# A change to a kernel

A Trainium2 kernel in raw Bass. Each change is traced through the code before it is run; then its result is given, and at the end why.

## The inputs

From the reference program:

~~~python
D_MODEL = 1024
BATCH = 1
SEQ = 1024
DEPTH = 2
DEC_BATCH = 8
DEC_SEQ = 1
PAST_LEN = 2048
PAGE_SIZE = 128
N_AB = (DEPTH + 1) // 2
N_C = DEPTH // 2
D_A = D_MODEL // 2
DK_A = 128
H_A = D_A // DK_A
DV_A = D_A // H_A
CHUNK_A = 64
D_B = D_MODEL // 2
HD_B = 64
H_B = D_B // HD_B
N_KV_B = 2
REP_B = H_B // N_KV_B
CMP_BLOCK = 32
CMP_STRIDE = 16
CMP_HIDDEN = 2 * HD_B
SEL_BLOCK = 64
N_SEL = 16
N_LOCAL = 2
WINDOW = 512
WIN_BLOCK = 128
QB_SEL = 64
D_C = D_MODEL
CHUNK_C = 128
G_C = 8
GC_DIM = D_C // G_C
D_FF = 4 * D_MODEL
A_COLS = 4 * D_A
KV_COLS = 2 * N_KV_B * HD_B
B_COLS = D_B + 3 * KV_COLS + 3 * H_B
AB_COLS = A_COLS + B_COLS
ATT_SCALE = HD_B ** -0.5
EPS = 1e-6
BIG = 1e6
kernel_name = "hgrn2_nsa_gmlp_hybrid_step"
_drawn_inputs = setup_inputs
def setup_inputs(seed: int = 0) -> dict:
    key = jax.random.key(seed)
    ks = jax.random.split(key, 32)
    nrm = lambda k, shape, scale: jax.random.normal(k, shape, jnp.float32) * scale
    n_pages = PAST_LEN // PAGE_SIZE
    n_pool = (DEC_BATCH * n_pages * 5) // 4
    w_buf = min(WINDOW, PAST_LEN)
    page_table = jax.random.permutation(ks[0], n_pool)[:DEC_BATCH * n_pages].reshape(DEC_BATCH, n_pages).astype(jnp.int32)
    return {
        "x_prompt": nrm(ks[1], (BATCH, SEQ, D_MODEL), 1.0),
        "x_sample": nrm(ks[2], (DEC_BATCH, DEC_SEQ, D_MODEL), 1.0),
        "cache_cmp_kv": nrm(ks[3], (N_AB, n_pool, PAGE_SIZE, 2, N_KV_B, HD_B), 1.0),
        "cache_sel_kv": nrm(ks[4], (N_AB, n_pool, PAGE_SIZE, 2, N_KV_B, HD_B), 1.0),
        "state_win_kv": nrm(ks[5], (N_AB, DEC_BATCH, w_buf, 2, N_KV_B, HD_B), 1.0),
        "state_hgrn": nrm(ks[6], (N_AB, DEC_BATCH, H_A, DK_A, DV_A), 0.5),
        "page_table": page_table,
        "norm_mix": 1.0 + nrm(ks[7], (DEPTH, D_MODEL), 0.1),
        "norm_ffn": 1.0 + nrm(ks[8], (DEPTH, D_MODEL), 0.1),
        "norm_final": 1.0 + nrm(ks[9], (D_MODEL,), 0.1),
        "w_in_ab": nrm(ks[10], (N_AB, D_MODEL, AB_COLS), D_MODEL ** -0.5),
        "w_out_ab": nrm(ks[11], (N_AB, D_A + D_B, D_MODEL), (D_A + D_B) ** -0.5),
        "hgrn_lower_bounds": nrm(ks[12], (N_AB, D_A), 0.5),
        "hgrn_norm": 1.0 + nrm(ks[13], (N_AB, DV_A), 0.1),
        "cmp_pe": nrm(ks[14], (N_AB, 2, CMP_BLOCK, HD_B), 0.1),
        "cmp_w1": nrm(ks[15], (N_AB, 2, CMP_BLOCK * HD_B, CMP_HIDDEN), (CMP_BLOCK * HD_B) ** -0.5),
        "cmp_w2": nrm(ks[16], (N_AB, 2, CMP_HIDDEN, HD_B), CMP_HIDDEN ** -0.5),
        "w_in_c": nrm(ks[17], (N_C, D_MODEL, 2 * D_C), D_MODEL ** -0.5),
        "ln_c_g": 1.0 + nrm(ks[18], (N_C, D_C), 0.1),
        "ln_c_b": nrm(ks[19], (N_C, D_C), 0.1),
        "w_s": nrm(ks[20], (N_C, G_C, CHUNK_C, CHUNK_C), CHUNK_C ** -0.5),
        "b_s": 1.0 + nrm(ks[21], (N_C, G_C, CHUNK_C), 0.1),
        "w_out_c": nrm(ks[22], (N_C, D_C, D_MODEL), D_C ** -0.5),
        "w_ffn1": nrm(ks[23], (DEPTH, D_MODEL, D_FF), D_MODEL ** -0.5),
        "w_ffn2": nrm(ks[24], (DEPTH, D_FF, D_MODEL), D_FF ** -0.5),
    }
def setup_inputs(seed=0):
    import zlib
    import numpy as np
    out = dict(_drawn_inputs(seed))
    spreads = {}
    factors = {}
    for name, (base, spread) in spreads.items():
        noise = np.random.default_rng([zlib.crc32(name.encode()), seed]).standard_normal(out[name].shape)
        drawn = base * np.exp(spread * noise) if base else spread * noise
        out[name] = __import__('jax').numpy.asarray(drawn.astype(out[name].dtype))
    for name, factor in factors.items():
        out[name] = (out[name] * factor).astype(out[name].dtype)
    return out
~~~

## The kernel

This version passes the check below. Parts that the changes do not touch are left out, as marked.

~~~python
from contextlib import ExitStack
import concourse.bass as bass
from concourse import mybir
F32 = mybir.dt.float32
F32R = mybir.dt.float32r
BF16 = mybir.dt.bfloat16
I32 = mybir.dt.int32
U8 = mybir.dt.uint8
ALU = mybir.AluOpType
ACT = mybir.ActivationFunctionType
AX = mybir.AxisListType
P = 128
D = 1024
SEQ = 1024
NB = 8
T = SEQ + NB
TC = T // 3
KT = D // P
NT = SEQ // P
# ... lines 20 to 23 left out
NCMP_P = 63
# ... lines 25 to 29 left out
def build(nc, x_prompt, x_sample, cache_cmp, cache_sel, state_win, state_hgrn, page_table,
# ... lines 31 to 35 left out
    with ctx:
        A = KT * T * 4
        base = (nc.sbuf_base + 31) // 32 * 32
        R_H = base
        R_X = R_H + A
        R_W = R_X + 2 * A
        R_G = R_W + 2 * 4 * UNIT + 4 * 8 * UNIT
        R_C = R_G + 2 * A
        def at(name, off, shape, dt=F32):
            return nc.alloc_sbuf_tensor_at(name, shape, dt, offset=off)
# ... lines 46 to 57 left out
        psum = ctx.enter_context(nc.psum_tensor("psum", [P, 8, 512], F32))
# ... lines 59 to 76 left out
        xhi = at("xhi", R_X, [P, KT, T], F32R)
        xlo = at("xlo", R_X + A, [P, KT, T], F32R)
# ... lines 79 to 111 left out
        uT = at("uT", R_G, [P, KT, T])
        vC = at("vC", R_G + A, [P, NT, D])
        lng = at("lng", R_H, [P, D])
        lnb = at("lnb", R_H + 4096, [P, D])
        ws_raw = at("ws_raw", R_H + 8192, [P, 8, P])
        wsT = at("wsT", R_H + 12288, [P, 8, P])
        bsb = at("bsb", R_H + 16384, [P, 8, P])
        vCs = at("vCs", R_H + 20480, [NB, D])
        ws00 = at("ws00", R_H + 24576, [NB, 8])
# ... lines 121 to 126 stand in the diff
        s_const = sem("const_ready")
        s_gain = sem("gains_landed")
        X_PARTS = ((0, 2), (2, 5), (5, KT))
        s_x = [sem(f"tokens_landed_or_hidden_spilled{part}") for part in range(3)]
        s_xT = sem("token_transposes")
# ... lines 132 to 135 left out
        unit_done = sem("unit_done")
# ... lines 137 to 146 left out
        x_free = sem("operand_tile_free")
# ... lines 148 to 151 left out
        dve_c = sem("dve_chain")
# ... lines 153 to 155 left out
        def link(eng, ins):
            s, k = (dve_c, "dve") if eng == "dve" else (act_c, "act")
            chain[k] += 1
            ins.then_inc(s, 1)
            return s, chain[k]
# ... lines 161 to 164 left out
        phases = {}
# ... lines 166 to 169 left out
        for name, n in (("ab_t", 16), ("ab_n", 10), ("ab_out", 8), ("ffn0", 2), ("c_v", 8), ("c_u", 8), ("c_out", 8), ("ffn1", 2)):
            plan(name, n)
        def wcols(w, c0, width):
            return w.rearrange("(k p) n -> p k n", p=P)[:, :, c0:c0 + width]
        def sp_units(sp, first, sources, rows=8):
# ... lines 175 to 184 left out
        def sp_ffn(sp, layer, first):
            w1 = w_ffn1[layer].rearrange("(k p) n -> p k n", p=P)
            w2 = w_ffn2[layer].rearrange("(k p) n -> p k n", p=P)
            def fast_unit(u):
                if u <= 2:
                    if u == 1:
                        sp.wait_ge(w_ready, first + 2)
                    else:
                        sp.wait_ge(unit_done, first - 1)
# ... lines 194 to 225 left out
            def part_back(x):
                c, o = divmod(x, 7)
                slot = x % 6
# ... lines 229 to 239 left out
                sp.dma_start(part_raw[slot][:, :, :], a_spill[o].rearrange("p (h t) -> p h t", h=2) if c == 7 else b_spill[c, o])\
# ... lines 241 to 317 left out
        def pool_out(pool, layer, first):
# ... lines 319 to 358 left out
            if layer:
# ... lines 360 to 364 left out
                pool.wait_ge(v_pool, pool_at(layer, "scaled"))
                pool.tensor_tensor(row, row, hT[:, KT - 1, :], ALU.add).then_inc(v_pool, 1)
        def pool_split(pool, first, count):
            def unit(u, o):
                s, r = u % 4, u % 2
                pool.wait_ge(w_landed[r], o * 8 + 16 * (u // 2 + 1))
                if u >= 4:
                    pool.wait_ge(unit_done, o + (u - 3))
                raw = wraw[:, r, :]
                pool.tensor_tensor(whl[:, s, 0, :], raw, zeroc[:, 0:1].to_broadcast([P, UNIT]),
                                   ALU.add).then_inc(w_hi, 1)
                pool.wait_ge(w_hi, o + (u + 1))
                pool.tensor_tensor(whl[:, s, 1, :], raw, whl[:, s, 0, :].bitcast(F32),
                                   ALU.subtract).then_inc(w_ready, 1)
            start = first
            while start < min(4, first + count):
                unit(start, 0)
                start += 1
            n = (first + count - start) // 4
            if n:
                with pool.Fori(0, n) as i:
                    for j in range(4):
                        unit(start + j, i * 4)
# ... lines 388 to 395 stand in the diff
                    w = whl[:, slot, wh, k * stride + c0:k * stride + c0 + P]
                    for c in range(3):
                        last = pe.matmul(psum[:, 3 * bset + c, 0:TC], w,
                                         rhs[ah][:, k0 + k, c * TC:(c + 1) * TC],
                                         start=(k == 0 and n == 0), stop=(k == kn - 1 and n == 2))
                if release and k < kn - 1:
                    last.then_inc(release, 1)
            last.then_inc(inc, 1)
# ... lines 404 to 411 left out
        def t_product_pair(pe, slot, rhs, inc, tiles, inside, freed=None, passes=PASSES, halves=False):
# ... lines 413 to 416 left out
            for k, b in steps:
                if b == 0:
                    if k in inside:
                        inside[k]()
                    pe.wait_ge(tiles[0], tiles[1] + (k + 1))
# ... lines 422 to 425 left out
                for n, (wh, ah) in enumerate(passes):
                    for c in range(3):
                        last = pe.matmul(bank_of(3 * b + c), whl[:, slot + b, wh, k * P:(k + 1) * P],
                                         cut(rhs[ah], k, c),
                                         start=(k == 0 and n == 0), stop=(k == KT - 1 and n == 2))
                if k == KT - 1:
                    last.then_inc(inc, 1)
        def n_product(pe, slot, bank, tile, inc, n_inc):
            lo, m = tile * P, (P if tile < NT else NB)
            for k in range(KT):
                for n, (wh, ah) in enumerate(PASSES):
                    w = whl[:, slot:slot + 2, wh, k * P:(k + 1) * P]
                    last = pe.matmul(psum[0:m, bank, 0:256].rearrange("m (a b) -> m a b", a=2),
                                     (xhi, xlo)[ah][:, k, lo:lo + m], w,
                                     start=(k == 0 and n == 0), stop=(k == KT - 1 and n == 2))
            last.then_inc(inc, n_inc)
        def n_products_by_k(pe, slot, inc, tiles, inside):
            for k, t0, t1 in [(k, t0, t0 + 3) for t0 in (0, 3) for k in range(4)] + [(k, 0, 6) for k in range(4, KT)]:
                if k == 5:
                    inside()
                pe.wait_ge(tiles[0], tiles[1] + (k + 1))
                if k == 0:
                    pe.wait_ge(f_h, 7 + t0 // 3 + F0)
                for t in range(t0, t1):
                    for n, (wh, ah) in enumerate(PASSES):
                        last = pe.matmul(psum[:, t, 0:256].rearrange("m (a b) -> m a b", a=2),
                                         (xhi, xlo)[ah][:, k, t * P:(t + 1) * P],
                                         whl[:, slot:slot + 2, wh, k * P:(k + 1) * P],
                                         start=(k == 0 and n == 0), stop=(k == KT - 1 and n == 2))
                    if k == KT - 1:
                        last.then_inc(inc, 1)
        def act_high(act, n, h_wait, x_free, k0=0, k1=KT):
            for k in range(k0, k1):
                h_wait(act, k)
                if k == 0 and x_free:
                    act.wait_ge(unit_done, x_free)
                act.activation(xhi[:, k, :], hT[:, k, :], ACT.Copy, scale=gains[:, n, k:k + 1]).then_inc(n_hi, 1)
        def act_high_behind(act, n, h_wait, last_unit):
# ... lines 464 to 470 stand in the diff
        def dve_low(dve, n, k):
            dve.wait_ge(n_hi, 8 * n + k + 1)
            dve.scalar_tensor_tensor(xlo[:, k, :], hT[:, k, :], gains[:, n, k:k + 1], xhi[:, k, :].bitcast(F32),
                                     ALU.mult, ALU.subtract).then_inc(n_lo, 1)
        def norm_tiles(n):
            return (acc, sqb) if n == 2 else (acc_mlp, sqb_mlp)
        def act_squares(act, n, k0, k1, h_wait):
            for k in range(k0, k1):
# ... lines 479 to 485 left out
        def pool_adds(pool, n, k0, k1):
            for k in range(k0, k1):
# ... lines 488 to 492 left out
        def pool_norm_units(pool, n, first):
            pool_adds(pool, n, 1, 5)
            pool_split(pool, first, 1)
            pool_adds(pool, n, 5, 6)
            pool_split(pool, first + 1, 1)
# ... lines 498 to 517 left out
        def pe_square_sums_sample(pe, layer):
            pe.wait_ge(n_acc, 7 * (2 * layer + 1))
            pe.matmul(psum[:, 6, 0:NB], ones[:, :], acc_mlp[:, SEQ:T], start=True, stop=True).then_inc(n_ss, 1)
# ... lines 521 to 525 left out
        def dve_factor_sample(dve, layer, dst):
            dve.wait_ge(n_ss, layer + 1)
            dve.tensor_scalar(dst[:, SEQ:T], psum[:, 6, 0:NB], 1.0 / D, EPS, ALU.mult, ALU.add).then_inc(n_ms, 1)
        def dve_factor_squared(dve, layer, dst):
            dve.wait_ge(n_sum, 2 * layer + 1)
            dve.tensor_scalar(dst[:, 0:SEQ].rearrange("p (a t) -> p a t", a=2), psum[:, 6:8, :], 1.0 / D, EPS,
# ... lines 532 to 542 left out
        def act_spread(act, i, dst):
            act.wait_ge(n_b, 2 * i + 1)
            act.activation(dst[:, 0:SEQ].rearrange("p (a t) -> p a t", a=2), psum[:, 6:8, :], ACT.Copy).then_inc(n_R0, 1)
            act.wait_ge(n_b, 2 * i + 2)
            act.activation(dst[:, SEQ:T], psum[:, 6, 0:NB], ACT.Copy).then_inc(n_R, 1)
# ... lines 548 to 583 left out
        def act_mlp():
# ... lines 585 to 587 left out
            for u in range(1, 16):
                for i in range(4 if u == 1 else 0, 7):
                    order += {0: [f"copy1_{u}"], 2: [f"relu_{u}", f"square_{u}"], 3: [f"copy5_{u}"]}.get(i, [])
# ... lines 591 to 601 left out
        def dve_mlp():
# ... lines 603 to 611 left out
            for j in range(49):
# ... lines 613 to 616 left out
                order += {47: ["g49", "g50"], 48: ["g52"]}.get(j, [f"g{j + 2}"])
# ... lines 618 to 623 left out
        def pool_mlp():
            order = [f"{u}.{x}" for u in range(1, 16) for x in (POOL_UNIT if u > 1 else POOL_FIRST)]
            order += [f"c{c}.{x}" for c in range(7) for x in POOL_OUT]
            return order + [f"plain{q}" for q in range(8)] + ["scaled", "with_residual"]
# ... lines 628 to 635 left out
        def fast_weights(first, u, i, x):
            place_ = (7 * (u - 1) + i) % 6
            slot = (first + (3, 0, 1)[place_ // 2]) % 4
            off = 512 * (place_ % 2)
            return whl[:, slot, x, off:off + 512].rearrange("p (k m) -> p k m", k=4)
# ... lines 641 to 656 left out
        def out_block(first, c, i, g):
            if i == 4:
                return second_sum(g)
            k0, odd = {0: (0, 0), 1: (2, 1), 2: (2, 0), 3: (0, 1), 5: (2, 0), 6: (0, 0)}[i]
            return out_raw(first, c, g)[:, :, :].rearrange("p k (a b m) -> p k a b m", a=2, b=2)[:, k0:k0 + 2, :, odd, :]
        def out_entry(c, i, g):
            return 14 * c + 2 * ORDER.index(i) + g
        def ring_place(first, n, x):
            n = 2 if n == 105 else (n + 3) % 6
            slot = (first + (3, 0, 1)[n // 2]) % 4
            off = 512 * (n % 2)
            return whl[:, slot, x, off:off + 512]
# ... lines 669 to 703 left out
        def fast_operand(i, x):
            if i in (0, 2, 5):
                k0, h = ((0, 0), None, (4, 0), None, None, (4, 1))[i]
# ... lines 707 to 801 left out
        def act_ffn(act, layer, first, behind=None):
            gain = gains[:, 2 * layer + 1, :]
            def high(u, i):
                if u > 15:
                    return
                raw = raw_unit(first, u)
                x = (raw[:, 0:4, 0:P], raw[:, 4:8, P:2 * P], raw[:, 4:8, 0:P], raw[:, 4:8, P:2 * P],
                     raw[:, 0:4, 0:P], raw[:, 4:8, 0:P], raw[:, 0:4, P:2 * P])[i]
                n = 7 * (u - 1) + i
                if i < 3:
                    act.wait_ge(m_rows[(u - 1) % 2], CACHE_ROWS[(u - 1) % 2] + 16 * ((16 if u % 2 else 15) * layer + (u - 1) // 2 + 1))
                else:
                    act.wait_ge(v_pool, pool_at(layer, f"{u}." + ("s1", "s2", "s4", "s3")[i - 3]))
                if n < 6:
                    act.wait_ge(unit_done, first + n // 2)
                else:
                    act.wait_ge(v_done, 309 * layer + n - 5)
                act.activation(fast_weights(first, u, i, 0), x, ACT.Copy).then_inc(sA, 1)
            def sums_high(x, after):
                act.wait_ge(sD, dve_at(layer, after))
                act.activation(shi[:, x, :, :], ssum[:, x, :, :], ACT.Copy).then_inc(sA, 1)
            def first_relu(m):
                act.wait_ge(unit_done, first + 2)
# ... lines 825 to 838 left out
            def out_high(n):
# ... lines 840 to 856 left out
                act.activation(out_weights(first, n, 0), x, ACT.Copy).then_inc(sA, 1)
            def part_high(x):
                act.wait_ge(s_wr[x % 4], part_landed(layer, x))
                act.activation(part_hi[x % 6][:, :, :], part_raw[x % 6][:, :, :], ACT.Copy).then_inc(sA, 1)
            for k in range(4):
                act.activation(ssum[:, S_T1, k, :], hT[:, k, 0:HT], ACT.Copy, scale=gain[:, k:k + 1]).then_inc(sA, 1)
# ... lines 863 to 868 left out
            for k in range(4):
                act.activation(ssum[:, S_T3, k, :], hT[:, k, HT:T], ACT.Copy, scale=gain[:, k:k + 1]).then_inc(sA, 1)
            high(1, 2)
            def copy_first(u):
# ... lines 873 to 875 left out
                act.activation(quarters(copy1), two_banks(banks_of(u)[0]), ACT.Copy).then_inc(sA, 1)
# ... lines 877 to 882 left out
            def copy_fourth(u):
# ... lines 884 to 886 left out
                act.activation(quarters(copy5), two_banks(banks_of(u)[3]), ACT.Copy).then_inc(sA, 1)
# ... lines 888 to 893 left out
            high(1, 4)
# ... lines 895 to 897 left out
            high(1, 5)
            copy_fourth(1)
            high(1, 6)
            for i in range(3):
                high(2, i)
            for u in range(1, 16):
                for i in range(4 if u == 1 else 0, 7):
# ... lines 905 to 911 left out
                    high(ahead // 7 + 1, ahead % 7)
# ... lines 913 to 933 left out
        def dve_ffn(dve, layer, first, behind=None):
# ... lines 935 to 937 left out
            def operand_sum(x, k0, dst, minus):
                for k in range(4):
                    dve.scalar_tensor_tensor(ssum[:, dst, k, :], x[:, k, :], gain[:, k0 + k:k0 + k + 1], ssum[:, minus, k, :],
# ... lines 941 to 1024 left out
            for j in range(49):
# ... lines 1026 to 1038 left out
                for x in {47: (49, 50), 48: (52,)}.get(j, (j + 2,)):
# ... lines 1040 to 1066 left out
        c_vn = sem("gmlp_v_normed")
        c_st = sem("gmlp_stats")
        c_sd = sem("gmlp_std")
        c_us = sem("gmlp_u_scaled")
        c_u = sem("gmlp_u_gelu")
        c_mix = sem("gmlp_mixed")
        c_y = sem("gmlp_y")
        c_hi = sem("gmlp_hi")
        c_lo = sem("gmlp_lo")
        c_res = sem("gmlp_residual")
        c_mw = sem("gmlp_mix_weights_ready")
        def sp_gmlp(sp):
# ... lines 1079 to 1085 left out
            sp.dma_start(bsb[:, :, :].rearrange("p g t -> p (g t)"),
# ... lines 1087 to 1093 left out
            pool.affine_select(out=ws_raw[:, :, :], in_=ws_raw[:, :, :], compare_op=ALU.is_ge, fill=0.0,
                               base=0, pattern=[[0, 8], [-1, P]], channel_multiplier=1)\
                .then_inc(c_tril, 1)
        def pool_gmlp_low(pool):
            for g in range(8):
                pool.wait_ge(c_hi, g + 1)
# ... lines 1100 to 1105 stand in the diff
                if pair == 0:
                    n_products_by_k(pe, u % 4, part_done, (n_lo, 8 * 2), lambda: pe_sums(pe, 2))
                if pair == 1:
                    pe_spread(pe, 1)
                for t in range(0 if pair else 6, NT + 1):
# ... lines 1111 to 1115 left out
                    n_product(pe, u % 4, n % 6, t, part_done if t < NT else unit_done,
                              1 if t < NT else 2)
            for k in range(KT):
# ... lines 1119 to 1123 left out
                                            ws_raw[:, g, :], ident[:, :])
                    last.then_inc(c_wT, 1)
                u = phases["c_u"] + k
                pe.wait_ge(w_ready, u + 1)
                if k < 2:
# ... lines 1129 to 1153 stand in the diff
                          x_free if n == KT - 1 else None)
        def act_gmlp(act):
            act_std(act, 2)
            for pair in range(4):
                u = phases["c_v"] + 2 * pair
                for t in range(NT + 1):
                    n = pair * 9 + t
                    cols = slice(256 * pair, 256 * pair + 256)
                    if t < NT:
# ... lines 1163 to 1165 left out
                        act.activation(vC[:, t, cols], psum[:, n % 6, 0:256], ACT.Gelu_apprx_tanh,
                                       scale=rstd[:, 2, t:t + 1]).then_inc(c_v, 1)
                    else:
                        act.wait_ge(unit_done, u + 2)
                        act.wait_ge(s_spill, 16 * 6)
                        act.activation(vCs[:, cols], psum[0:NB, n % 6, 0:256], ACT.Gelu_apprx_tanh,
# ... lines 1172 to 1186 stand in the diff
                if k == 0:
                    dve.wait_ge(n_R, 3)
                dve.tensor_tensor(thirds(uT[:, k, :]), pset(k % 2), thirds(uT[:, KT - 1, :]), ALU.mult).then_inc(c_us, 1)
            dve_rstd(dve, 2)
            dve.wait_ge(s_spill, 16 * 6)
            s, v = link("dve", dve.memset(vagg[:, :, :], 1.0))
            dve.wait_ge(s, v)
            for t in range(NT + 1):
                m = P if t < NT else NB
                src = vC[:, t, :] if t < NT else vCs[:, :]
# ... lines 1197 to 1201 left out
            scaled(0)
            dve.wait_ge(c_sd, 1)
            dve.wait_ge(c_in, 16 * 5)
            for g in range(8):
                dve.tensor_scalar(i8w[:, g, :], ident[0:NB, 0:NB], ws00[:, g:g + 1], None, ALU.mult)\
                    .then_inc(c_mw, 1)
            s, v = link("dve", dve.reciprocal(vagg[:, :, 3], vagg[:, :, 2]))
            dve.wait_ge(s, v)
            for t in range(NT + 1):
                m = P if t < NT else NB
                src = vC[:, t, :] if t < NT else vCs[:, :]
# ... lines 1213 to 1215 left out
                s, v = link("dve", dve.tensor_tensor(src, src, lng[0:m, :], ALU.mult))
                dve.wait_ge(s, v)
                dve.tensor_tensor(src, src, lnb[0:m, :], ALU.add).then_inc(c_vn, 1)
                if t % 2 == 1:
                    scaled((t + 1) // 2)
# ... lines 1221 to 1236 stand in the diff
                dve.tensor_tensor(u3, u3, mixed, ALU.mult).then_inc(c_y, 1)
                dve.wait_ge(c_y, g + 1)
            for n in range(KT):
                if n == KT - 1:
# ... lines 1241 to 1243 left out
                dve.wait_ge(unit_done, phases["c_out"] + n + 1)
# ... lines 1245 to 1292 left out
        def sp_ab(sp):
# ... lines 1294 to 1308 left out
            for x in range(3):
                sp.wait_ge(a_v, 9 * (x + 2))
                cols = slice(256 * x, 256 * x + 256)
                sp.dma_start(kvs[0:SEQ, cols].rearrange("(i p) c -> p i c", p=P), kvst[:, :, :]).then_inc(a_st, 16)
                sp.dma_start(kvs[SEQ:T, cols], kvst_s[:, :]).then_inc(a_st, 16)
# ... lines 1314 to 1322 left out
        def pe_ab(pe):
# ... lines 1324 to 1330 left out
            t_product_pair(pe, 0, (xhi, xlo), unit_done, (n_lo, 0), inside, passes=((0, 0), (1, 0), (0, 1)))
            for u in range(2, 16):
                pe.wait_ge(w_ready, u + 1)
                pe.wait_ge(a_ps, u - 1)
                t_product(pe, u % 4, u % 2, (xhi, xlo), 0, KT, P, 0, unit_done)
            pe.wait_ge(a_wgs, 4)
            pe.wait_ge(a_ps, 15)
            for k in range(KT):
                for n in range(2):
                    for c in range(3):
                        last = pe.matmul(psum[0:56, c, 0:TC], wgs[:, k, :], (xhi, xlo)[n][:, k, c * TC:(c + 1) * TC],
                                         start=(k == 0 and n == 0), stop=(k == KT - 1 and n == 1))
            last.then_inc(a_g, 1)
            for pair in range(5):
# ... lines 1345 to 1348 left out
                for t in range(NT + 1):
# ... lines 1350 to 1362 left out
                    n_product(pe, u % 4, (n + 4) % 6, t, part_done if t < NT else unit_done,
                              1 if t < NT else 2)
        def act_ab(act):
# ... lines 1366 to 1374 left out
            act.activation(thirds(gateT[:, :]), psum[0:56, 0:3, 0:TC], ACT.Copy).then_inc(a_gs, 1)
# ... lines 1376 to 1401 left out
        def dve_ab(dve):
# ... lines 1403 to 1405 left out
            for u in range(16):
                kind, j = u // 4, u % 4
                dve.wait_ge(unit_done, u + 1)
# ... lines 1409 to 1425 left out
            for pair in range(5):
                u = phases["ab_n"] + 2 * pair
                for t in range(NT + 1):
# ... lines 1429 to 1435 left out
                    else:
                        dve.wait_ge(unit_done, u + 2)
# ... lines 1438 to 1605 left out
        def pool_mid(pool):
# ... lines 1607 to 1611 left out
            pool.wait_ge(unit_done, AB_END)
# ... lines 1613 to 1632 left out
        def dve_mid(dve):
# ... lines 1634 to 1681 left out
            def joined(x):
# ... lines 1683 to 1690 left out
                for z in range(2):
                    own_ = psum[:, 2 + k, 128 * z:128 * z + 128].rearrange("p (g m) -> p g m", g=2)[:, :, 0:n]
                    dst = hid[:, k, :, :].rearrange("p g (m z) -> p z g m", z=2)[:, z, :, 0:min(n, 64)]
                    ins = dve.tensor_tensor(dst, own_, p2s[:, :, 0:n], ALU.add)
# ... lines 1695 to 1723 left out
            dve.wait_ge(unit_done, AB_END)
            dve.tensor_scalar(kE[:, :, SEQ:T], fT[:, :, SEQ:T], -1.0, 1.0, ALU.mult, ALU.add).then_inc(g_k0, 1)
# ... lines 1726 to 1753 left out
            dve.scalar_tensor_tensor(gT[:, :, SEQ:T], oss[:, 0, :].rearrange("p (h b) -> p h b", h=NH), hgain,
                                     gT[:, :, SEQ:T], ALU.mult, ALU.mult).then_inc(g_ys, 1)
# ... lines 1756 to 1789 left out
        def act_mid(act):
            def pairs(x, part=slice(0, 4)):
                c, k = divmod(x, 2)
                for gi, half, g in half_groups(x)[part]:
# ... lines 1794 to 1802 left out
                    act.activation(dst, src, ACT.Copy).then_inc(m_xp, 1)
            def gelu(x):
                c, k = divmod(x, 2)
                n = NCMP_P if c == 0 else NCMP_S
                if x < JOINED:
                    act.wait_ge(m_h, x + 1)
                    w = NCMP_P + 2 if c == 0 else NCMP_S
                    src = psum[:, 2 + k, 0:2 * w].rearrange("p (g n) -> p g n", g=2)[:, :, 0:n]
                else:
                    act.wait_ge(m_hp, x - JOINED + 1)
                    src = hid[:, k, :, 0:n]
                if c == 0:
                    s, v = link("act", act.activation(hbias[:, k:k + 1], psum[:, 2 + k, 64:65], ACT.Copy))
                    act.wait_ge(s, v)
                elif x < JOINED:
                    act.wait_ge(m_o, c)
                act.activation(hid[:, k, :, 0:n], src, ACT.Gelu_apprx_tanh, bias=hbias[:, k:k + 1]).then_inc(m_hg, 1)
            def keys(c):
# ... lines 1821 to 1823 left out
                act.activation(kbT[:, :, :].rearrange("p h t -> p (h t)"), psum[:, 5, :], ACT.Copy).then_inc(g_kev, 1)
            def high(c):
                act.wait_ge(g_y, c + 1)
                t = slice(c * P, (c + 1) * P)
                act.activation(xhi[:, 0:NH, t], gT[:, :, t], ACT.Copy).then_inc(g_hi, 1)
# ... lines 1829 to 1847 left out
            act.wait_ge(unit_done, AB_END)
# ... lines 1849 to 1854 left out
            for k in range(2):
                for s in range(2):
                    act.activation(xq[k][:, :, :].rearrange("p g (e n) -> p g e n", e=8)[:, :, :, 64 + s],
                                   psum[:, 4, 16 * k + 8 * s:16 * k + 8 * s + 8].unsqueeze(1).to_broadcast([P, 2, 8]),
                                   ACT.Copy).then_inc(m_pv, 1)
# ... lines 1860 to 1863 left out
            for l in range(2, LEVELS):
# ... lines 1865 to 1872 left out
                if l == 6:
# ... lines 1874 to 1877 left out
                    act.activation(hv[64:P, :, :, 64:P], av[64:P, :, :, :], ACT.Copy).then_inc(g_ha, 1)
                    act.activation(hv[0:64, :, :, 0:64], av[0:64, :, :, :], ACT.Copy).then_inc(g_ha, 1)
# ... lines 1880 to 1918 left out
            act.activation(xhi[:, 0:NH, SEQ:T], gT[:, :, SEQ:T], ACT.Copy).then_inc(g_hi, 1)
# ... lines 1920 to 2103 left out
        def sp_mid(sp):
# ... lines 2105 to 2110 left out
            sp.wait_ge(unit_done, AB_END)
            sp.wait_ge(a_st, 64 * 3)
            for e in range(2):
                sp.dma_start(rows[:, 0, :, 256 * e:256 * e + 256],
                             kvs[0:SEQ, 0:256].rearrange("(m p e) c -> e p m c", p=P, e=2)[e]).then_inc(m_rowp, 16)
# ... lines 2116 to 2130 left out
            sp.dma_start(kvp[:, :, :], kvs[0:SEQ, 256:768].rearrange("(i p) c -> p i c", p=P)).then_inc(p_kv, 16)
            sp.dma_start(kvnew[:, :], kvs[SEQ:T, :]).then_inc(m_kn, 16)
# ... lines 2133 to 2220 left out
        def act_keys(act):
            for n in range(8):
# ... lines 2223 to 2225 left out
                act.activation(kh[:, bg, c], psum[:, 5 + n % 3, :], ACT.Copy).then_inc(p_kd, 1)
# ... lines 2227 to 2248 left out
        def act_queries(act, i, first, end):
# ... lines 2250 to 2253 left out
            for q, high, low in query_parts(i)[first:end]:
                act.activation(high, q, ACT.Copy).then_inc(p_qh, 1)
        def dve_queries(dve, i, first, end):
            dve.wait_ge(p_qh, 2 * i + end)
            for q, high, low in query_parts(i)[first:end]:
                dve.tensor_tensor(low, q, high.bitcast(F32), ALU.subtract).then_inc(p_ql, 1)
        def pe_nsa(pe):
# ... lines 2261 to 2264 left out
            def scores(n):
# ... lines 2266 to 2274 left out
                if kind == "c":
# ... lines 2276 to 2280 left out
                    for h in range(HB):
                        r = slice(64 * (h % 2), 64 * (h % 2) + 64)
                        c0 = (h // 2) * NCMP_P
# ... lines 2284 to 2302 left out
                for b0 in range(0, nb, 4):
# ... lines 2304 to 2313 left out
                    if diag_:
                        c0 = (nb - 1 - b0) * P
# ... lines 2316 to 2348 left out
            def values(n):
# ... lines 2350 to 2363 left out
                else:
                    lo = 0 if kind == "s" else max(0, i - 4)
                    c0 = (128 if kind == "s" else 384) + 64 * (h // 4)
# ... lines 2367 to 2400 left out
        def act_nsa(act):
# ... lines 2402 to 2421 left out
            def evacuate(n):
                kind, i, h = jobs[n]
                if kind == "t":
                    act.wait_ge(p_T, banks_done(n))
                    act.activation(xhi[:, 4:8, i * P:(i + 1) * P],
                                   psum[:, 4 + first_bank[n] % 2, :].rearrange("p (u t) -> p u t", u=4),
                                   ACT.Copy).then_inc(p_ea, 1)
# ... lines 2429 to 2460 left out
        def dve_nsa(dve):
# ... lines 2462 to 2485 left out
            def low_half(n):
                kind, i, h = jobs[n]
                dve.wait_ge(p_ea, banks_done(n))
                dve.tensor_tensor(xlo[:, 4:8, i * P:(i + 1) * P],
                                  psum[:, 4 + first_bank[n] % 2, :].rearrange("p (u t) -> p u t", u=4),
                                  xhi[:, 4:8, i * P:(i + 1) * P].bitcast(F32), ALU.subtract).then_inc(p_tl, 1)
# ... lines 2492 to 2605 left out
        kn = at("kn", R_H + 18016, [P, NB])
# ... lines 2607 to 2753 left out
        def act_sample_step(act, x, bank):
            act.wait_ge(p_T, step_done(x))
            if x == 0:
                act.activation(qs[:, :], psum[0:NB, bank, :], ACT.Copy).then_inc(p_ea, 1)
            elif x == 1:
                act.activation(kn[:, :], psum[:, bank, 0:NB], ACT.Copy).then_inc(p_ea, 1)
            elif x == 2:
                act.activation(qm[:, :, :].rearrange("p b r -> p (b r)"), psum[:, bank, :], ACT.Copy).then_inc(p_ea, 1)
            elif x == 3:
                act.activation(pcs[:, :], psum[0:R, bank, 0:NCMP_S], ACT.Copy).then_inc(p_ea, 1)
            elif x == 4:
                act.wait_ge(sD, DVE_S["pgz"])
                act.activation(pg[:, 1:1 + NCMP_S], psum[0:R, bank, 0:NCMP_S], ACT.Copy).then_inc(p_ea, 1)
            else:
                act.activation(ptc[0:NCMP_S, :], psum[0:NCMP_S, bank, 0:R], ACT.Copy).then_inc(p_ea, 1)
# ... lines 2769 to 2812 left out
        def dve_new_key(dve):
# ... lines 2814 to 2819 left out
            dve.tensor_scalar(knz[:, :, 1], kn[:, :], -1.0, None, ALU.mult).then_inc(sD, 1)
# ... lines 2821 to 2867 left out
        def pe_sample(pe):
# ... lines 2869 to 2954 left out
            for g in range(2):
                for r in range(4):
                    a, z = slice(64 * g, 64 * g + 64), 64 * (r % 2)
                    c0 = (r // 2) * NB
# ... lines 2959 to 2965 left out
        def first_out_unit(pe, c, k0, k1):
# ... lines 2967 to 2974 left out
            if c == 2 and k1 == KT:
                last.then_inc(unit_done, 1)
        def act_key_copy(act, p, i):
# ... lines 2978 to 2980 left out
            act.activation(keys_tile(p)[:, i, :], psum[:, key_bank(p, i), :], ACT.Copy).then_inc(sA, 1)
# ... lines 2982 to 3006 left out
        def dve_sample(dve):
            def step(ins):
# ... lines 3009 to 3072 left out
            step(dve.tensor_tensor(rowd[:, :, :], rows1[:, 0, :].unsqueeze(1).to_broadcast([2, 5, 32]), nms, ALU.subtract))
            dve.wait_ge(sP, PE_S[f"V{LAST}"])
            step(dve.tensor_copy(osel[:, 1, :], psum[:, 3, 0:P]))
# ... lines 3076 to 3080 left out
            step(dve.tensor_tensor(rown[:, :, :], rowd[:, :, :], rows1[:, 2, :].unsqueeze(1).to_broadcast([2, 5, 32]),
                                   ALU.mult))
            dve.wait_ge(sP, PE_S["wc"])
            step(dve.tensor_tensor(wsel[:, :, :], e32[:, :].unsqueeze(1).to_broadcast([P, 2, 32]),
                                   psum[:, 6, 320:322].unsqueeze(2).to_broadcast([P, 2, 32]), ALU.mult))
            step(dve.tensor_tensor(pnT[:, :].rearrange("b (y q x) -> b y q x", y=2, q=4),
# ... lines 3087 to 3091 left out
            step(dve.tensor_copy(osb[:, :], psum[:, 7, 256:256 + R]))
            dve.wait_ge(sA, ACT_S["hi"])
            step(dve.tensor_tensor(xlo[:, 4:8, SEQ:T].rearrange("p (g v) b -> p g v b", g=2),
                                   psum[:, 6:8, 0:2 * NB].rearrange("p g (v b) -> p g v b", v=2),
                                   xhi[:, 4:8, SEQ:T].bitcast(F32).rearrange("p (g v) b -> p g v b", g=2),
                                   ALU.subtract))
        o_res = sem("ab_residual")
        def pe_about(pe):
            for n in range(1, KT):
# ... lines 3101 to 3104 left out
                t_product(pe, u % 4, n % 2, (xhi, xlo), 0, KT, P, 0, unit_done, None, x_free if n == KT - 1 else None)
        EARLY = 4
        def dve_about(dve):
            for n in range(KT):
# ... lines 3109 to 3112 left out
                dve.wait_ge(unit_done, phases["ab_out"] + n + 1)
# ... lines 3114 to 3126 left out
        def pe_columns(pe, k):
            for part, (k0, k1) in enumerate(X_PARTS):
                if k == k0:
# ... lines 3130 to 3142 left out
        def dve_first(dve):
# ... lines 3144 to 3147 left out
            dve.tensor_copy(hT[:, :, SEQ:T], psum[:, 7, 64:64 + KT * NB].rearrange("p (k b) -> p k b", k=KT))\
# ... lines 3149 to 3174 left out
        def y_cols(t):
            return (slice(t * P, (t + 1) * P), P) if t < NT else (slice(SEQ, T), NB)
# ... lines 3177 to 3181 left out
        def pe_last(pe):
            def back(s, k0, k1):
                t = Y_ORDER[s]
                c, m = y_cols(t)
                for k in range(k0, k1):
# ... lines 3187 to 3242 left out
        def _(sp):
            for part, (k0, k1) in enumerate(X_PARTS):
# ... lines 3245 to 3252 left out
                c = slice(P * k0, P * k1)
# ... lines 3254 to 3266 left out
            sp_ffn(sp, 0, phases["ffn0"])
            units = [wcols(w_in_c[0], D + P * j, P) for j in range(8)]
            sp_units(sp, phases["c_v"], units[:4])
            sp_gmlp(sp)
            sp_units(sp, phases["c_v"] + 4, units[4:])
# ... lines 3272 to 3278 stand in the diff
            sp_reload(sp)
            sp_units(sp, phases["c_out"] + 4, units[4:])
            sp_ffn(sp, 1, phases["ffn1"])
            sp_gain_rows(sp)
            for s, t in enumerate(Y_ORDER):
# ... lines 3284 to 3292 left out
        def _(pool):
# ... lines 3294 to 3310 left out
            pool_split(pool, phases["ab_t"], 2)
            pool_split(pool, phases["ab_t"] + 2, 2)
            pool_masks(pool)
            pool_split(pool, phases["ab_t"] + 4, 22)
# ... lines 3315 to 3317 left out
            pool_split(pool, phases["ab_out"], 1)
            pool.wait_ge(sP, PE_S["base"])
            pool_split(pool, phases["ab_out"] + 1, 2)
            pool.wait_ge(sP, PE_S[f"V{place('s6')}"])
            pool_split(pool, phases["ab_out"] + 3, 5)
# ... lines 3323 to 3326 left out
            pool_split(pool, u, 1)
            pool.wait_ge(v_done, tile_done(0, 2))
            pool_split(pool, u + 1, 1)
            pool_adds(pool, 2, 1, 8)
            pool.wait_ge(v_done, tile_done(0, 7))
# ... lines 3332 to 3340 stand in the diff
        @block.scalar
        def _(act):
            act.dma_start(xtok_s[:, :], x_sample.rearrange("b a d -> (b a) d")).then_inc(s_gain, 16)
            for n, g in enumerate((norm_mix[0], norm_ffn[0], norm_mix[1], norm_ffn[1])):
                act.dma_start(small_rows[n * KT:(n + 1) * KT, :], g.rearrange("(k p) -> k p", p=P))\
# ... lines 3346 to 3363 left out
            act_high_behind(act, 3, h_c, phases["c_out"] + 8)
# ... lines 3365 to 3422 left out
~~~

## The check

Each version is built for the chip and then run in the instruction-level simulator with its race detector on. The run must end, and the outputs must be finite and agree with the reference within bounds. A version can fail by a data race, a semaphore race, a deadlock, NaN or inf, wrong values, a read of memory that it has not written, or a refusal by the build. The simulator fills memory that was never written with NaN and refuses most reads of bytes that still belong to an earlier tile. The race detector takes semaphore waits and drains, with what follows from them, as order. Queue order serves between TensorE's matmuls and transposes, except in the row-tile case below; on another engine it does not order a compute instruction's write after an earlier compute instruction's read, whatever the distance. It also counts as data races, when nothing orders them, two engines on one PSUM bank and 32-partition quadrant, reads included; two matmuls from different row tiles of one tiling mode into one bank and quadrant; and two Pool instructions in which different Q7 cores both read or both write the same 16 partitions, the cores being counted from each operand's start partition. A wait on an engine's compute instruction covers its earlier compute instructions. Most reads of SBUF or PSUM bytes last written under another tensor's name are refused, padding included.

## Change 1, to the kernel above

~~~diff
--- before.py
+++ after.py
@@ -121,6 +121,7 @@
         i8w = at("i8w", R_H + 24608, [NB, 8, NB])
         vstat = at("vstat", R_H + 24864, [P, 9, 2, 6])
         vagg = at("vagg", R_H + 25760, [P, 9, 4])
+        mixed_s = at("mixed_s", R_H + 25920, [P, 8, NB])
         hg = at("hg", R_X, [P, KT, T])
         ytok = at("ytok", R_X + A, [P, NT, D])
         ytok_s = at("ytok_s", R_W, [NB, D])
@@ -388,8 +389,10 @@
             for u in range(start + 4 * n, first + count):
                 unit(u, 0)
         PASSES = ((0, 0), (0, 1), (1, 0))
-        def t_product(pe, slot, bset, rhs, k0, kn, stride, c0, inc, tiles=None, release=None):
+        def t_product(pe, slot, bset, rhs, k0, kn, stride, c0, inc, tiles=None, release=None, between=None):
             for k in range(kn):
+                if between and k in between:
+                    between[k]()
                 if tiles:
                     pe.wait_ge(tiles[0], tiles[1] + (k + 1))
                 for n, (wh, ah) in enumerate(PASSES):
@@ -464,7 +467,7 @@
             for k in range(KT):
                 h_wait(act, k)
                 if k < KT - 1:
-                    act.wait_ge(x_free, (KT - 1) * (n // 2) + k + 1)
+                    act.wait_ge(x_free, (KT - 1) * (n - 1) + k + 1)
                 else:
                     act.wait_ge(unit_done, last_unit)
                 act.activation(xhi[:, k, :], hT[:, k, :], ACT.Copy, scale=gains[:, n, k:k + 1]).then_inc(n_hi, 1)
@@ -1100,6 +1103,22 @@
                 pool.tensor_tensor(xlo[:, g, :], uT[:, g, :], xhi[:, g, :].bitcast(F32), ALU.subtract)\
                     .then_inc(c_lo, 1)
         def pe_gmlp(pe):
+            def mix_samples():
+                pe.wait_ge(c_vn, 9)
+                pe.wait_ge(c_mw, 9)
+                for g in range(8):
+                    last = pe.matmul(psum[:, 6, NB * g:NB * (g + 1)], vCs[:, g * P:(g + 1) * P], i8w[:, g, :],
+                                     start=True, stop=True)
+                last.then_inc(c_mix, 1)
+            def mix(g):
+                if g:
+                    pe.wait_ge(c_y, g)
+                else:
+                    pe.wait_ge(c_mw, 10)
+                for c in range(NT):
+                    last = pe.matmul(psum[:, 6 + c // 4, (c % 4) * P:(c % 4 + 1) * P],
+                                     vC[:, c, g * P:(g + 1) * P], wsT[:, g, :], start=True, stop=True)
+                last.then_inc(c_mix, 1)
             for pair in range(4):
                 u = phases["c_v"] + 2 * pair
                 pe.wait_ge(w_ready, u + 2)
@@ -1129,25 +1148,14 @@
                     pe.wait_ge(c_v, 36)
                 else:
                     pe.wait_ge(c_us, k - 1)
-                t_product(pe, u % 4, k % 2, (xhi, xlo), 0, KT, P, 0, unit_done)
-            pe.wait_ge(c_vn, 9)
-            pe.wait_ge(c_mw, 9)
-            for g in range(8):
-                s = 3 * (g % 2)
-                if g < 2:
-                    pe.wait_ge(c_us, 7 + g)
-                else:
-                    pe.wait_ge(c_y, g - 1)
-                for c in range(NT):
-                    pe.matmul(psum[:, s + c // 4, (c % 4) * P:(c % 4 + 1) * P],
-                              vC[:, c, g * P:(g + 1) * P], wsT[:, g, :], start=True, stop=True)
-                pe.matmul(psum[:, s + 2, 0:NB], vCs[:, g * P:(g + 1) * P], i8w[:, g, :],
-                          start=True, stop=True).then_inc(c_mix, 1)
+                mixes = {KT - 3: ((7, None),), KT - 2: ((0, 0), (2, 1), (4, 2), (6, 3)), KT - 1: ((0, 4), (2, 5), (4, 6), (6, 7))}.get(k, ())
+                t_product(pe, u % 4, k % 2, (xhi, xlo), 0, KT, P, 0, unit_done, None, x_free if k == KT - 1 else None,
+                          {step: mix_samples if g is None else lambda g=g: mix(g) for step, g in mixes})
             for n in range(KT):
                 u = phases["c_out"] + n
                 pe.wait_ge(w_ready, u + 1)
                 if n < 2:
-                    pe.wait_ge(c_y, 7 + n)
+                    pe.wait_ge(c_us, 7 + n)
                 else:
                     pe.wait_ge(c_res, n - 1)
                 t_product(pe, u % 4, n % 2, (xhi, xlo), 0, KT, P, 0, unit_done, (c_lo, 0) if n == 0 else None,
@@ -1172,15 +1180,26 @@
                                        scale=rstd[0:NB, 2, NT:NT + 1]).then_inc(c_v, 1)
                         if pair == 0:
                             act_spread(act, 1, uT[:, KT - 1, :])
-            for k in range(KT):
+            def gelu(k):
                 act.wait_ge(c_us, k + 1)
                 act.activation(uT[:, k, :], uT[:, k, :], ACT.Gelu_apprx_tanh).then_inc(c_u, 1)
+            def high(g):
+                act.wait_ge(c_y, g + 1)
+                if g < KT - 1:
+                    act.wait_ge(x_free, KT - 1 + g + 1)
+                else:
+                    act.wait_ge(unit_done, phases["c_u"] + KT)
+                act.activation(xhi[:, g, :], uT[:, g, :], ACT.Copy).then_inc(c_hi, 1)
+            for k in range(KT - 1):
+                gelu(k)
                 if k == 0:
                     act.wait_ge(c_st, 9)
                     act.activation(vagg[:, :, 2], vagg[:, :, 1], ACT.Sqrt, bias=epsc[:, 0:1]).then_inc(c_sd, 1)
-            for g in range(8):
-                act.wait_ge(c_y, g + 1)
-                act.activation(xhi[:, g, :], uT[:, g, :], ACT.Copy).then_inc(c_hi, 1)
+            for g in range(6):
+                high(g)
+            gelu(KT - 1)
+            high(6)
+            high(7)
         def dve_gmlp(dve):
             def scaled(k):
                 dve.wait_ge(unit_done, phases["c_u"] + k + 1)
@@ -1221,16 +1240,20 @@
             dve.wait_ge(c_wT, 1)
             dve.tensor_copy(wsT[:, :, :].rearrange("p (a g) t -> p a (g t)", a=2), psum[:, 6:8, :])\
                 .then_inc(c_mw, 1)
-            for k in range(5, KT):
-                scaled(k)
+            dve.wait_ge(c_mix, 1)
+            dve.tensor_copy(mixed_s[:, :, :].rearrange("p g b -> p (g b)"), psum[:, 6, 0:8 * NB]).then_inc(c_mw, 1)
+            scaled(5)
             for g in range(8):
-                b = 3 * (g % 2)
-                dve.wait_ge(c_mix, g + 1)
+                if g == 0:
+                    dve.wait_ge(c_mw, 10)
+                if g in (4, 7):
+                    scaled({4: 6, 7: 7}[g])
+                dve.wait_ge(c_mix, g + 2)
                 dve.wait_ge(c_u, g + 1)
-                mixed = psum[:, b:b + 2, :].rearrange("p a (c t) -> p (a c) t", c=4)
+                mixed = psum[:, 6:8, :].rearrange("p a (c t) -> p (a c) t", c=4)
                 s, v = link("dve", dve.tensor_tensor(mixed, mixed, bsb[:, g:g + 1, :].to_broadcast([P, NT, P]), ALU.add))
                 dve.wait_ge(s, v)
-                s, v = link("dve", dve.scalar_tensor_tensor(uT[:, g, SEQ:T], psum[:, b + 2, 0:NB], bsb[:, g, 0:1],
+                s, v = link("dve", dve.scalar_tensor_tensor(uT[:, g, SEQ:T], mixed_s[:, g, :], bsb[:, g, 0:1],
                                                             uT[:, g, SEQ:T], ALU.add, ALU.mult))
                 dve.wait_ge(s, v)
                 u3 = uT[:, g, 0:SEQ].rearrange("p (c t) -> p c t", t=P)
@@ -3272,7 +3295,7 @@
             sp_units(sp, phases["c_u"], [wcols(w_in_c[0], P * j, P) for j in range(8)])
             units = [wcols(w_out_c[0], P * j, P) for j in range(8)]
             sp_units(sp, phases["c_out"], units[:4])
-            sp.wait_ge(c_mix, 8)
+            sp.wait_ge(c_mix, 9)
             sp.wait_ge(c_y, 8)
             store(sp, chunk_v_sample.rearrange("a b c d -> (a b c) d"), vCs[:, :])
             sp.wait_ge(s_out, stores[0])
@@ -3332,9 +3355,9 @@
             pool_split(pool, u + 2, 1)
             pool_split(pool, u + 3, 5)
             pool_gmlp(pool)
-            pool_split(pool, phases["c_u"], 12)
+            pool_split(pool, phases["c_u"], 10)
             pool_gmlp_low(pool)
-            pool_split(pool, phases["c_out"] + 4, 4)
+            pool_split(pool, phases["c_out"] + 2, 6)
             pool_norm_units(pool, 3, phases["ffn1"])
             pool_fast(pool, 1, phases["ffn1"])
             pool_out(pool, 1, phases["ffn1"])
~~~

### Trace

1. Hunks in order.
 - `mixed_s`: new SBUF tensor at R_H+25920, [128, 8, 8] F32, 256 bytes.
 - `t_product`: new `between` dictionary of callables, run before step k.
 - `act_high_behind`: `x_free` base (KT-1)*(n//2) becomes (KT-1)*(n-1).
 - `pe_gmlp`: `mix_samples` into bank 6; `mix(g)` into banks 6 and 7; both called inside c_u products 5, 6 and 7; product 7 releases `x_free`; the old mix block, on banks 0 to 5, goes; c_out products 0 and 1 wait on `c_us` instead of `c_y`.
 - `act_gmlp`: gelu 0..6, high 0..5, gelu 7, high 6, high 7, with `x_free` waits.
 - `dve_gmlp`: copy to `mixed_s` (c_mw 10), scaled(6) and scaled(7) moved into the g loop, `c_mix` shifted by one.
 - SP: `c_mix` 9. Pool: splits 10, low halves, then 6.

2. Does `mixed_s` overlap a neighbour? `vagg` is 9*4*4 = 144 bytes from 25760 and ends at 25904. `mixed_s` runs from 25920 to 26176, inside A = 8*1032*4 = 33024. As hT, these bytes lie in row 6 (24768 to 28896), the row that holds `vagg`. The DVE executed `dve.wait_ge(s_spill, 16 * 6)` before its first write here. The copy fills all 64 columns under the same name before any read. The operand is PSUM in, SBUF out on the DVE, which is legal.

3. Is the dictionary built as intended? `mix_samples if g is None else lambda g=g: mix(g)` binds g per entry. Product 5 gets {7: samples}; product 6 gets {0: mix0, 2: mix1, 4: mix2, 6: mix3}; product 7 gets mix4 to mix7 at 0, 2, 4, 6. Other products get an empty dictionary, which is false. `t_product`'s `last` is its own local, so the mix does not steal the increment.

4. `x_free` counts. The release fires for k < 7, so each releasing product gives 7. `pe_about` n=7 gives 1..7, c_u product 7 gives 8..14, c_out product 7 gives 15..21. `high(g)` for g ≤ 6 waits 8+g, so 8..14, matching steps 0..6. `high(7)` waits `unit_done` at c_u+8, the end of product 7. `act_high_behind` n=3 waits 7*2+k+1 = 15..21. For n=1 both formulas give base 0; for n=2 both give 7. All increments are on PE, in order.

5. Does `high(g)` overwrite a row still being read? The increment of step g is on its last matmul, after all three passes over xhi and xlo row g. The Trainium skill's TensorE page says matmuls complete in program order, so the increment covers the earlier ones. Pool writes xlo row g after `c_hi` g+1, which follows ACT's wait. Closed for both halves.

6. Bank 6 and 7 history. The transposes of ws_raw go through banks 6:8 and are copied by DVE into `wsT` as c_mw 9. `mix_samples` waits c_vn 9 and c_mw 9, so the copy has finished. It writes columns 0..63 of bank 6 and raises c_mix to 1. DVE waits c_mix 1, copies, c_mw 10. `mix(0)` waits c_mw 10. Then DVE for g waits c_mix g+2, and `mix(g+1)` waits c_y g+1, which is on the final multiply, the last DVE read of the mixed banks. Every PE/DVE turn on the two banks is therefore handed over by a semaphore.

7. Row tiles: `mix_samples` has K=8, the rest K=128. Its bank neighbours are the transposes (before c_mw 9) and mix(0) (after c_mw 10), so cross-tile order is semaphore order. Each mix matmul is start and stop in one, with disjoint columns. Cleared written-bits harm nothing, since nothing accumulates in banks 6 and 7. The product groups live in banks 0..2 and 3..5 and are not cleared by them.

8. Deadlock, early part. scaled(1..4) run at t=1, 3, 5, 7. Product 5 waits c_us 4 = scaled(3). At its step 7 it needs c_vn 9, which comes at t=8 after scaled(4), which needs product 4 only. It also needs c_mw 9, which needs c_wT. The line selecting the k at which the transposes are issued is left out; k ≤ 5 serves. DVE then waits c_mix 1 and runs scaled(5), which needs product 5, whose remaining step is now free.

9. Middle: product 6 waits c_us 5 = scaled(4). mix(0) needs c_mw 10, set before scaled(5). mix(1) needs c_y 1: DVE g=0 needs c_mix 2 and c_u 1. mix(3) at step 6 needs c_y 3; DVE g=2 has c_mix 4 from mix(2) and c_u 3. Product 6 ends. Product 7 waits c_us 6 = scaled(5), which also frees its bank set. DVE g=3 takes c_mix 5 and gives c_y 4; mix(4) at step 0 waits c_y 4.

10. End: DVE g=4 first runs scaled(6), needing only product 6. That gives c_us 7 and gelu(6), after which ACT enters `high`. DVE g=4 uses c_mix 6 and c_u 5; mix(5) waits c_y 5; mix(6) waits c_y 6; DVE g=6 needs c_u 7 and c_mix 8; mix(7) waits c_y 7 at step 6. Product 7 then completes. DVE g=7 runs scaled(7), c_us 8. ACT's highs 0..5 need c_y 6 and x_free 13, met by step 5, so gelu(7) is reached, c_u 8, and DVE g=7 finishes. high(6) and high(7) follow. No cycle.

11. The factor row uT[:, 7, :] is read by scaled(0..6) and is overwritten only by scaled(7); gelu(7) waits c_us 8, so the later order still suits it. DVE for g reads `mixed_s` after its own c_mw 10 wait at g=0.

12. c_out product 0 uses bank set 0, last read by scaled(6), so c_us 7 suffices. Product 1 uses set 1, read by scaled(7), c_us 8. Product 0's row data is gated by `c_lo`; product 1 follows on PE.

13. Pool and SP. Split of 10 covers c_u 0..7 and c_out 0, 1; unit c_out+1 needs product c_u+5 finished, which comes freely. The low halves then need c_hi, independent of later splits. c_out 2 needs w_ready from the second call. The two counts give 2 rounds plus 2, and 1 round plus 2, so 16 units as before. SP loads four units, with raw rows r = u % 2; units 2 and 3 need only splits 0 and 1, presumably by `sp_units`, whose body is left out. SP then waits c_mix 9 and c_y 8, so the reload over wsT, bsb and `mixed_s` follows their last reads.

14. Weighing: the riskiest new access is PE's writing of banks 6 and 7 beside DVE's in-place work, closed by `pe.wait_ge(c_y, g)` and `pe.wait_ge(c_mw, 10)`. The next is xhi overwritten inside product 7, closed by the x_free count 8+g. The remaining doubt is the unseen k of the transposes, where a late one would hang, and any unseen wait on `c_mix` or `x_free`. The forecast is a pass.

Verdict before the run: it passes the check (chance of passing: 82 in 100).

### Result

The version passed the check.

## Why change 1 passed

A near version failed with a data race:

~~~text
PsumBankConflict: PSUM bank conflict (core 0): DVE READ(psum) and the earlier PE WRITE(psum) both use PSUM bank 0, partitions 0-31, and nothing orders them: the earlier instruction is PE instruction #13952 and engine DVE is only synchronized with PE instructions through #13936.
Prior Instruction I-29367 :  PE Matmult out=[dt.float32@psum_set:[[4096, 128], [1, 344]]] in=[dt.float32r@xhi_61_set+1032:[[8256, 128], [1, 344]], dt.float32r@whl_64_set+5248:[[8192, 128], [1, 128]]] start_tensor_calc=False stop_tensor_calc=False tile_size=(128, 128) tile_position=(0, 0) 
[cut]
~~~

From that version to this one (the hunks that bear on the fault; one other is left out):

~~~diff
--- before.py
+++ after.py
@@ -122,4 +122,5 @@
         vstat = at("vstat", R_H + 24864, [P, 9, 2, 6])
         vagg = at("vagg", R_H + 25760, [P, 9, 4])
+        mixed_s = at("mixed_s", R_H + 25920, [P, 8, NB])
         hg = at("hg", R_X, [P, KT, T])
         ytok = at("ytok", R_X + A, [P, NT, D])
@@ -1102,10 +1103,17 @@
                 pool.tensor_tensor(xlo[:, g, :], uT[:, g, :], xhi[:, g, :].bitcast(F32), ALU.subtract)\
                     .then_inc(c_lo, 1)
-        def mixed_sample(g):
-            return psum[:, 0, 400 + NB * g:400 + NB * (g + 1)]
         def pe_gmlp(pe):
+            def mix_samples():
+                pe.wait_ge(c_vn, 9)
+                pe.wait_ge(c_mw, 9)
+                for g in range(8):
+                    last = pe.matmul(psum[:, 6, NB * g:NB * (g + 1)], vCs[:, g * P:(g + 1) * P], i8w[:, g, :],
+                                     start=True, stop=True)
+                last.then_inc(c_mix, 1)
             def mix(g):
                 if g:
                     pe.wait_ge(c_y, g)
+                else:
+                    pe.wait_ge(c_mw, 10)
                 for c in range(NT):
                     last = pe.matmul(psum[:, 6 + c // 4, (c % 4) * P:(c % 4 + 1) * P],
@@ -1141,12 +1149,7 @@
                 else:
                     pe.wait_ge(c_us, k - 1)
-                if k == KT - 2:
-                    pe.wait_ge(c_vn, 9)
-                    pe.wait_ge(c_mw, 9)
-                    for g in range(8):
-                        pe.matmul(mixed_sample(g), vCs[:, g * P:(g + 1) * P], i8w[:, g, :], start=True, stop=True)
-                mixes = {KT - 2: ((0, 0), (2, 1), (4, 2), (6, 3)), KT - 1: ((0, 4), (2, 5), (4, 6), (6, 7))}.get(k, ())
+                mixes = {KT - 3: ((7, None),), KT - 2: ((0, 0), (2, 1), (4, 2), (6, 3)), KT - 1: ((0, 4), (2, 5), (4, 6), (6, 7))}.get(k, ())
                 t_product(pe, u % 4, k % 2, (xhi, xlo), 0, KT, P, 0, unit_done, None, x_free if k == KT - 1 else None,
-                          {step: lambda g=g: mix(g) for step, g in mixes})
+                          {step: mix_samples if g is None else lambda g=g: mix(g) for step, g in mixes})
             for n in range(KT):
                 u = phases["c_out"] + n
@@ -1238,14 +1241,18 @@
             dve.tensor_copy(wsT[:, :, :].rearrange("p (a g) t -> p a (g t)", a=2), psum[:, 6:8, :])\
                 .then_inc(c_mw, 1)
+            dve.wait_ge(c_mix, 1)
+            dve.tensor_copy(mixed_s[:, :, :].rearrange("p g b -> p (g b)"), psum[:, 6, 0:8 * NB]).then_inc(c_mw, 1)
             scaled(5)
             for g in range(8):
+                if g == 0:
+                    dve.wait_ge(c_mw, 10)
                 if g in (4, 7):
                     scaled({4: 6, 7: 7}[g])
-                dve.wait_ge(c_mix, g + 1)
+                dve.wait_ge(c_mix, g + 2)
                 dve.wait_ge(c_u, g + 1)
                 mixed = psum[:, 6:8, :].rearrange("p a (c t) -> p (a c) t", c=4)
                 s, v = link("dve", dve.tensor_tensor(mixed, mixed, bsb[:, g:g + 1, :].to_broadcast([P, NT, P]), ALU.add))
                 dve.wait_ge(s, v)
-                s, v = link("dve", dve.scalar_tensor_tensor(uT[:, g, SEQ:T], mixed_sample(g), bsb[:, g, 0:1],
+                s, v = link("dve", dve.scalar_tensor_tensor(uT[:, g, SEQ:T], mixed_s[:, g, :], bsb[:, g, 0:1],
                                                             uT[:, g, SEQ:T], ALU.add, ALU.mult))
                 dve.wait_ge(s, v)
~~~

The weak place is PSUM shared between PE and DVE while a product is still running. The deciding rule, from the check and the Trainium skill's PSUM page, is that two engines on one bank and quadrant must be ordered even when their columns are disjoint.

The near version put the sample mixes at `psum[:, 0, 400 + NB * g:400 + NB * (g + 1)]`, in bank 0. Product 6 uses bank set 0, and its first third writes columns 0 to 343 of bank 0. DVE read `mixed_sample(g)` inside its g loop, released by mixes issued between that product's steps. The message names that pair: a DVE read of bank 0 against PE #13952, 344 columns wide, reading `xhi` at +1032 (row 1), with DVE synchronized only through #13936. From #13937 to #13952 there are 16 matmuls: step 0's nine and the first seven of step 1, the last of them the third pass over bank 0. So #13936 is the last matmul of `mix(0)`, for which DVE waits at g = 0, and the DVE read is the `scalar_tensor_tensor` of g = 0.

This version mixes the samples in bank 6, outside both product sets. DVE copies them once, after `dve.wait_ge(c_mix, 1)`, into `mixed_s` in SBUF, and the g loop reads `mixed_s[:, g, :]`. `pe.wait_ge(c_mw, 10)` keeps `mix(0)` off bank 6 until that copy ends, and `pe.wait_ge(c_y, g)` orders each later mix.

The trace in hindsight. The forecast was right. Step 6 decided it: it followed banks 6 and 7 from the transposes through c_mw 9, c_mix 1, c_mw 10 and each c_y. Step 12 covered the product bank sets, and step 11 that DVE's later reads come from `mixed_s`. Recounted: `vagg` ends at 25904, the x_free ranges are 8..14 and 15..21, c_mix ends at 9, and the splits are 10 + 6.



Step 8 left open the k at which the transposes are issued, and step 13 presumed the body of `sp_units`; both rested on left-out lines. The pass settles that neither hangs in the simulator. On a chip: not run.

To carry over. When small matmuls are interleaved into a running product, check that no bank the other engine reads between its steps is one the product writes with nothing ordering the two, disjoint columns included. A result copied out of such a bank needs a wait that holds the bank's next PE write until the copy ends.
